# A change to a kernel

A Trainium2 kernel in raw Bass. Each change is traced through the code before it is run; then its result is given, and at the end why.

## The inputs

From the reference program:

~~~python
D_MODEL = 1024
BATCH = 1
SEQ = 256
DEPTH = 2
GRID_W = 64
CTX_LEN = 256
N_MIXERS = 4
ALPHA = (2 * DEPTH) ** 0.25
BETA = (8 * DEPTH) ** -0.25
LN_EPS = 1e-5
RMS_EPS = 1e-6
NEG_INF = -1e30
ROPE_THETA = 10000.0
Q_BLOCK = 128
F32 = jnp.float32
HGRN_HEADS = 8
HGRN_DK = D_MODEL // HGRN_HEADS
HGRN_DV = D_MODEL // HGRN_HEADS
GLA_CHUNK = 64
SWA_Q_HEADS = 16
SWA_KV_HEADS = 4
SWA_HEAD_DIM = D_MODEL // SWA_Q_HEADS
SWA_WINDOW = 128
NA_HEADS = 16
NA_HEAD_DIM = D_MODEL // NA_HEADS
NA_WIN_ROWS = 8
NA_WIN_COLS = 16
GQA_Q_HEADS = 8
GQA_KV_HEADS = 2
GQA_HEAD_DIM = D_MODEL // GQA_Q_HEADS
PEER_HEADS = 8
PEER_NKEYS = 128
PEER_N = PEER_NKEYS * PEER_NKEYS
PEER_DQ = 256
PEER_TOPK = 16
PEER_CHUNK = 128
kernel_name = 'hybrid_diffusion_hgrn2_swa_natten_gqa_peer'
_drawn_inputs = setup_inputs
def setup_inputs(seed: int = 0) -> dict:
    key = jax.random.key(seed)
    ks = iter(jax.random.split(key, 32))
    nrm = lambda shape, scale: jax.random.normal(next(ks), shape, F32) * scale
    occ = [len(range(m, DEPTH, N_MIXERS)) for m in range(N_MIXERS)]
    d = D_MODEL
    out_scale = d ** -0.5 * BETA
    return {
        'x': nrm((BATCH, SEQ, d), 1.0),
        'c': nrm((BATCH, d), 1.0),
        'ctx': nrm((BATCH, CTX_LEN, d), 1.0),
        'c_ctx': nrm((d,), 1.0),
        'mod_w': nrm((DEPTH, d, 6 * d), d ** -0.5),
        'mod_b': nrm((DEPTH, 6 * d), 0.02),
        'ln_g': 1.0 + nrm((DEPTH, 2, d), 0.02),
        'ln_b': nrm((DEPTH, 2, d), 0.02),
        'peer_wq': nrm((DEPTH, d, PEER_HEADS * PEER_DQ), d ** -0.5),
        'peer_keys': nrm((DEPTH, PEER_HEADS, 2, PEER_NKEYS, PEER_DQ // 2), (PEER_DQ // 2) ** -0.5),
        'peer_u': nrm((DEPTH, PEER_N, d), d ** -0.5),
        'peer_v': nrm((DEPTH, PEER_N, d), BETA),
        'hgrn_w_in': nrm((occ[0], d, 5 * d), d ** -0.5),
        'hgrn_lb_logits': nrm((DEPTH + 1, HGRN_HEADS * HGRN_DK), 0.1),
        'hgrn_norm_g': 1.0 + nrm((occ[0], HGRN_DV), 0.02),
        'hgrn_w_out': nrm((occ[0], d, d), out_scale),
        'swa_w_in': nrm((occ[1], d, (SWA_Q_HEADS + 2 * SWA_KV_HEADS) * SWA_HEAD_DIM), d ** -0.5),
        'swa_sink': nrm((occ[1], SWA_Q_HEADS), 0.1),
        'swa_w_out': nrm((occ[1], SWA_Q_HEADS * SWA_HEAD_DIM, d), out_scale),
        'na_w_in': nrm((occ[2], d, 3 * NA_HEADS * NA_HEAD_DIM), d ** -0.5),
        'na_rpb': nrm((occ[2], NA_HEADS, 2 * NA_WIN_ROWS - 1, 2 * NA_WIN_COLS - 1), 0.02),
        'na_w_out': nrm((occ[2], NA_HEADS * NA_HEAD_DIM, d), out_scale),
        'gqa_w_in': nrm((occ[3], d, (GQA_Q_HEADS + 2 * GQA_KV_HEADS) * GQA_HEAD_DIM), d ** -0.5),
        'gqa_q_norm': 1.0 + nrm((occ[3], GQA_HEAD_DIM), 0.02),
        'gqa_k_norm': 1.0 + nrm((occ[3], GQA_HEAD_DIM), 0.02),
        'gqa_w_out': nrm((occ[3], GQA_Q_HEADS * GQA_HEAD_DIM, d), out_scale),
    }
def setup_inputs(seed=0):
    import zlib
    import numpy as np
    out = dict(_drawn_inputs(seed))
    spreads = {}
    factors = {'hgrn_lb_logits': 7.898, 'hgrn_norm_g': 3.844, 'swa_sink': 64.0}
    for name, (base, spread) in spreads.items():
        noise = np.random.default_rng([zlib.crc32(name.encode()), seed]).standard_normal(out[name].shape)
        drawn = base * np.exp(spread * noise) if base else spread * noise
        out[name] = __import__('jax').numpy.asarray(drawn.astype(out[name].dtype))
    for name, factor in factors.items():
        out[name] = (out[name] * factor).astype(out[name].dtype)
    return out
~~~

## The kernel

This version passes the check below. Parts that the changes do not touch are left out, as marked.

~~~python
from contextlib import ExitStack
import numpy as np
import concourse.bass as bass
from concourse import mybir
F32 = mybir.dt.float32
F32R = mybir.dt.float32r
U32 = mybir.dt.uint32
U8 = mybir.dt.uint8
ALU = mybir.AluOpType
ACT = mybir.ActivationFunctionType
AX = mybir.AxisListType
P = 128
D = 1024
KT = D // P
SEQ = 256
CTX = 256
TOK = SEQ + CTX
NB = TOK // P
DEPTH = 2
# ... lines 20 to 24 left out
CHUNKS = 6
# ... lines 26 to 31 left out
RING_G = 4
# ... lines 33 to 40 left out
ACT_T = 3
NK = 128
# ... lines 43 to 47 left out
C_ID, C_IOTA, C_ONE, C_ROT, C_COS, C_SIN, C_MASK = 0, 128, 256, 384, 512, 768, 1024
# ... lines 49 to 51 left out
        self.eng, self.sem, self.base, self.k = eng, sem, 0, 0
# ... lines 53 to 57 left out
    def link(self, ins):
        self.did(ins)
        self.wait()
    def enter(self, i, per):
        self.start = self.base + self.k
        self.base, self.k, self.per = self.start + i * per, 0, per
    def leave(self, n):
        assert self.k == self.per, (self.k, self.per)
        self.base, self.k = self.start + n * self.per, 0
def build(nc, a):
    ctx = ExitStack()
    with ctx:
        def sem(name):
            return ctx.enter_context(nc.semaphore(name))
        def sb(name, shape, dt=F32):
# ... lines 73 to 77 left out
        arena = sb("arena", [P, AW])
        const = sb("const", [P, 384])
        modcol = sb("modcol", [P, DEPTH, 96])
        small = sb("small", [P, 160])
# ... lines 82 to 86 left out
        h_hi, h_lo = h_parts[:, 0, :, :], h_parts[:, 1, :, :]
        p_hi = sb("p_hi", [P, 2, ND_MAX], F32R)
        p_lo = sb("p_lo", [P, 2, ND_MAX], F32R)
        banks = [ctx.enter_context(nc.psum_tensor(f"bank{i}", [P, 512], F32)) for i in range(8)]
# ... lines 91 to 96 left out
        ident = const[:, C_ID:C_ID + P]
        iota = const[:, C_IOTA:C_IOTA + P]
        mean_w = const[:, C_ONE:C_ONE + P]
        W = [0, WSLOT]
        A_HT = 2 * WSLOT
# ... lines 102 to 112 left out
        hT = ar(A_HT, 4096, k=KT, t=TOK)
        oT = ar(A_OT, 4096, k=KT, t=TOK)
        xtok = ar(W[1], 4096, b=NB, d=D)
        A_LN = A_HD + 2048
        ln_x = ar(A_LN, 4096, b=NB, d=D)
        ln_t = ar(A_LN + 4096, 4096, s=4, d=D)
        ln_m = ar(A_LN + 8192, 2048, s=2, d=D)
        ln_g = ar(A_LN + 10240, 1024)
        ln_b = ar(A_LN + 11264, 1024)
        cond = small[:, 0:16].rearrange("p (s k) -> p s k", s=2)
        lb = small[:, 16:24]
        omlb = small[:, 24:32]
        ng = small[:, 32:33]
        lgt = small[:, 33:57].rearrange("p (r h) -> p r h", r=3)
        sink = small[:, 57:73]
        stat = small[:, 73:153]
        neg_half = small[:, 153:154]
# ... lines 130 to 144 left out
        wm_b = sem("mod_sums")
        modT_a = sem("mod_rows_turned")
# ... lines 147 to 150 left out
        mod_c = sem("mod_columns")
        x_in = sem("x_loaded")
        xT_pe = sem("x_transposed")
        hT_done = sem("hT_ready")
        hT_h = sem("hT_high")
# ... lines 156 to 178 left out
        rbc = sem("head_scales_spread")
# ... lines 180 to 186 stand in the diff
        ln_o = sem("ln_finished")
        x_out = sem("x_stored")
        x1T = sem("tokens_transposed")
        h1 = sem("tokens_modulated")
        hh = sem("tokens_high_part")
        hl = sem("tokens_low_part")
# ... lines 193 to 205 left out
        ch_t = sem("choices_transposed")
# ... lines 207 to 213 stand in the diff
        gin_in = [sem(f"gates_loaded{i}") for i in range(2)]
# ... lines 215 to 232 left out
        y_ac = [sem(f"expert_outputs{i}") for i in range(2)]
        qk_pe = sem("swa_projected")
        qk_sb = sem("swa_copied")
# ... lines 236 to 248 left out
        B_HF = 2 * WSLOT
# ... lines 250 to 255 left out
        hf = ar(B_HF, 4096, k=KT, t=TOK)
# ... lines 257 to 280 left out
        oh_j = ar(6144, 2048, s=2, d=D)
# ... lines 282 to 286 left out
        y_tok = ar(B_HF + 5120, 1024)
# ... lines 288 to 291 left out
        WOUT_ORDER = [[(0, 1), (1, 1), (0, 0), (1, 0), (2, 0), (3, 0), (2, 1), (3, 1)], [(0, 1), (0, 0), (1, 0), (1, 1)]]
        Y_BLOCK = [[max(k for k, x in enumerate(o) if x[0] == b) + 1 for b in range(len(o) // 2)] for o in WOUT_ORDER]
# ... lines 294 to 299 left out
        def wt(slot):
            return ar(W[slot], KT * WCOLS, k=KT, n=WCOLS)
        def wh(slot):
            return ar(W[slot], WSLOT, k=KT, n=HCOLS)
        ORDER = ([("head", i) for i in range(HEADS)]
# ... lines 305 to 308 left out
        def tiles8(buf, slot):
            return buf[:, slot, :].rearrange("p (t j) -> p t j", t=8)
# ... lines 311 to 321 left out
        wm = ar(A_HT + 2 * D, 2 * D, s=2, d=D)
# ... lines 323 to 330 stand in the diff
        modT = arena[0:32, A_KC + 512:A_KC + 512 + 2 * P].rearrange("p (s d) -> p s d", s=2)
        def mcol(layer, s, chunk, k):
            n = 2 * (chunk * KT + k) + s
            return modcol[:, layer, n:n + 1]
        def hd(slot, off, n):
            return arena[:, A_HD + slot * HD + off:A_HD + slot * HD + off + n]
        O_Q, O_QD, O_KD, O_C, O_G, O_V, O_AT = 0, 512, 1536, 2560, 4608, 5120, 5632
# ... lines 338 to 350 left out
        CHAIN = FW + BW
# ... lines 352 to 357 left out
        rawq = ar(A_C1 + 1024, 1024, s=2, t=512)
# ... lines 359 to 371 left out
        BLOCKS = [[0, 1, 2, 3], [2, 3]]
        DENSE = [[1, 2, 3], [2, 3]]
        STREAMS = [[0, 1], [1]]
        TS = [slice(0, TOK), slice(256, TOK)]
        DS = [slice(P, TOK), slice(256, TOK)]
        ND = [384, 256]
        H1_BASE = [0, 16]
        PS_BASE = [0, 16]
# ... lines 380 to 385 stand in the diff
        GROUPS = NK // 8
# ... lines 387 to 397 left out
        def _(sp):
            def tile(name, i):
                k = RING[(name, i)]
                s = k % 2
                was, at = ORDER[k - 2]
# ... lines 403 to 448 left out
            def ln_rows(layer, which, streams, base, blocks, src):
                chunk = 2 if which == 0 else 5
                at = (layer * CHUNKS + chunk) * D
                sp.wait_ge(ln_o, base)
# ... lines 453 to 459 stand in the diff
                for i in range(2):
                    tile(["wq0", "wq1"][p], i)
                sp.dma_start(kp.rearrange("p m n -> p (m n)"), a["keys"][p]).then_inc(keys_in, 16)
            def mod_block(i, ring):
                sp.wait_ge(wm_b, i + 1)
                sp.dma_start(ring[:, i % 2, :], a["wm"][i]).then_inc(wm_in[i % 2], 16)
            def x_of(b):
                return a["ctx"][0, b * P:b * P + P, :] if b < 2 else a["x"][0, (b - 2) * P:(b - 1) * P, :]
# ... lines 468 to 474 stand in the diff
                tile(names, 3)
                sp.wait_ge(qw_l, 16 * (p + 1))
                N0, K0, nB = p * PAIRS, KA[p], KA[p] // 8
                def load(name, j, raw, q, done):
                    sp.dma_start(raw[:, q, :], a[name][p, j]).then_inc(done[q], 16)
# ... lines 480 to 507 left out
                at = (CHUNKS + [2, 5][p]) * D
# ... lines 509 to 554 left out
                def ln_row(i):
                    at = CHUNKS * D * p + 5 * D
                    if i < 2:
                        sp.dma_start(ln_m[:, i, :], modd[i, at:at + D].partition_broadcast(P)).then_inc(ln_min, 16)
                    elif i == 2:
                        sp.dma_start(ln_g, a["ln_g"][p, 1].partition_broadcast(P)).then_inc(ln_in, 16)
                    elif i == 3:
                        sp.dma_start(ln_b, a["ln_b"][p, 1].partition_broadcast(P)).then_inc(ln_in, 16)
                    elif i < 6:
                        sp.dma_start(cb_e[:, i - 4, :], cs[i - 4, :].partition_broadcast(P)).then_inc(cb_in, 16)
                def experts_and_row(j, q, N):
                    experts(j, q, N)
# ... lines 567 to 572 stand in the diff
                        group(n, experts)
                    with sp.Fori(8, GROUPS - 1) as n:
# ... lines 575 to 581 stand in the diff
                    if j == NK - 5:
                        sp.wait_ge(p_do[1], 1 + N0 + PAIRS - 4)
                        gates(NK // 4 - 1, 1)
# ... lines 585 to 587 left out
                if p == 0:
# ... lines 589 to 607 stand in the diff
            for i in range(M_WOUT + 2, M_LOOP):
                mod_block(i, wm)
            peer_first(0)
# ... lines 611 to 617 stand in the diff
            peer_first(1)
            peer(1)
            sp.wait_ge(x_out, 32)
        @block.tensor
        def _(pe):
            mm = nc.tensor.matmul
# ... lines 624 to 640 left out
            for i in range(FIRST):
# ... lines 642 to 645 left out
                for k in range(KT):
                    last = mm(banks[i % 2][0:2, :], cond[:, :, k], w[:, k, :], start=(k == 0), stop=(k == KT - 1))
                last.then_inc(mod_pe, 1)
# ... lines 649 to 664 stand in the diff
                    pe.wait_ge(hw_l, 5 * g + (c + 1))
                out = banks[c][:, :]
                for k in range(4 * half, 4 * half + 4):
                    for i, (w, x) in enumerate(((w_hi, h_hi[:, k, :]), (w_hi, h_lo[:, k, :]), (w_lo, h_hi[:, k, :]))):
# ... lines 669 to 770 left out
            pe.wait_ge(mod_c, 2)
# ... lines 772 to 774 left out
            for h in range(HEADS):
                pe.wait_ge(rdiag, h + 1)
                mm(banks[h % 4][:, :], mean_w, rmsdiag(h), start=True, stop=True).then_inc(rbc, 1)
# ... lines 778 to 794 stand in the diff
# ... lines 795 to 797 left out
# ... lines 798 to 803 stand in the diff
# ... lines 804 to 816 left out
                for g in range(16):
                    query_unit(g)
# ... lines 819 to 825 stand in the diff
# ... lines 826 to 855 left out
                with pe.Fori(0, ND[p] // 16) as n:
# ... lines 857 to 867 stand in the diff
                    pe.wait_ge(p_l[q], 1 + N + 1)
                    pe.wait_ge(v_l[q], 1 + N + 1)
                    for b in range(nd):
                        for half in range(2):
# ... lines 872 to 888 left out
                for j in range(NK - 7, NK):
                    if j + 1 < NK:
# ... lines 891 to 898 stand in the diff
                for m in range(4):
# ... lines 900 to 905 stand in the diff
                    pe.wait_ge(qk_sb, n_qk + 1)
                    if n_qk == 0:
                        pe.wait_ge(swa_c, 16)
                    mm(banks[2 + n_qk % 2][:, 0:SEQ], rot, rawq[:, n_qk % 2, 0:SEQ], start=True, stop=True).then_inc(rot_pe, 1)
                    n_qk += 1
            w = arrived("qkv", 2)
            for m in range(2):
                pe.wait_ge(rope, n_qk - 1)
                for k in range(KT):
                    last = mm(banks[n_qk % 2][:, :], wt(w)[:, k, m * P:(m + 1) * P], hT[:, k, :], start=(k == 0), stop=(k == KT - 1))
                last.then_inc(qk_pe, 1)
                pe.wait_ge(qk_sb, n_qk + 1)
                mm(banks[2 + n_qk % 2][:, 0:SEQ], rot, rawq[:, n_qk % 2, CTX:TOK], start=True, stop=True).then_inc(rot_pe, 1)
                n_qk += 1
            for b in range(NB):
                for k in range(KT):
                    last = mm(banks[4 + b // 2][:, (b % 2) * 256:(b % 2 + 1) * 256], hT[:, k, b * P:(b + 1) * P], wt(w)[:, k, 256:512],
# ... lines 923 to 925 left out
            def att_scores(i):
                kv, b = ATT[i // 4]
                j, half, bank = 4 * (kv // 2) + i % 4, kv % 2, banks[i % 4]
                cols = slice(b * P, (b + 1) * P)
# ... lines 930 to 969 left out
        def _(act):
            af_ = nc.scalar.activation
            in_hand(act, ON_ACT)
            act.wait_ge(setup_t, 1)
            af_(cond.rearrange("p s k -> p (s k)"), banks[2][:, 0:16], ACT.Sigmoid).then_inc(setup_a, 1)
# ... lines 975 to 994 stand in the diff
            def sigmoid(g, slot, c):
                off = (O_Q, coff(0) + TOK, coff(0), O_G)[c]
                act.wait_ge(proj, 4 * g + c + 1)
                af_(hd(slot, off, TOK), banks[c][:, :], ACT.Sigmoid).then_inc(sig, 1)
            def values(g, slot, n):
                act.wait_ge(vproj, 2 * g + n)
                af_(hd(slot, O_V, TOK), banks[7][:, :], ACT.Copy).then_inc(vsb, 1)
# ... lines 1002 to 1051 left out
            def peer(p):
                blocks, nd = BLOCKS[p], len(DENSE[p])
                def high_w(g):
                    if g >= 16:
                        return
                    i, m = g // 4, g % 4
                    k = RING[(["wq0", "wq1"][p], i)]
                    if m == 0:
                        act.wait_ge(w_loaded[k % 2], 16 * (k // 2 + 1))
# ... lines 1061 to 1078 stand in the diff
                        high_w(g + 4)
                        act.wait_ge(qw_pe, 16 * p + g + 1)
                        if i or p:
                            act.wait_ge(ps_pe, PS_BASE[p] + len(blocks) * i)
                        af_(qp[:, m, TS[p]], banks[QB[m]][:, TS[p]], ACT.Copy).then_inc(pq_sb, 1)
                    for n, b in enumerate(blocks):
                        act.wait_ge(ps_pe, PS_BASE[p] + len(blocks) * i + n + 1)
                        af_(sc[:, b, 4 * i:4 * i + 4, :].rearrange("p m n -> p (m n)"), banks[4 + n % 2][:, :], ACT.Copy).then_inc(ps_sb, 1)
# ... lines 1087 to 1121 left out
                for n in range(nd):
                    act.wait_ge(ch_t, CH_BASE[p] + n + 1)
                    ins = af_(ijw[:, :, n * P:(n + 1) * P], banks[6 + n % 2][:, 0:3 * P].rearrange("p (c t) -> p c t", c=3), ACT.Copy)
                    ins.then_inc(ch_sb, 1)
                def weigh(q, n):
                    act.wait_ge(coleq[q], n + G_BASE[p] + 1)
                    for t in range(ACT_T):
# ... lines 1129 to 1135 stand in the diff
                        act.wait_ge(g_out[c], 1 + 16 * (SPILLED[p][c] + k))
                    for half in range(2):
                        act.wait_ge(g_pe[q], 1 + 2 * (n + G_BASE[p]) + half + 1)
                        t0 = 16 * (at % 2) + 8 * q + 4 * half
                        dst = gb[:, c, :, t0:t0 + 4, :].rearrange("p j t f -> p t j f")
                        af_(dst, banks[2 * q + half][:, :].rearrange("p (t j f) -> p t j f", t=4, f=4), ACT.Copy).then_inc(g_sb[q], 1)
# ... lines 1142 to 1172 left out
                for j in range(K0):
                    raw, done = (v_raw, v_in) if j % 4 < 2 else (u_raw, u_in)
                    step(j % 2, j // 2 + N0, (j + 1) % 2, (j + 1) // 2 + N0, j + 1 >= K0, False, raw, done, N0 + K0 // 4 + j // 4)
                step(0, K0 // 2 + N0, 1, K0 // 2 + N0, more=K0 > 0)
                if p == 0:
# ... lines 1178 to 1180 left out
                    af_(p_tok, s_tok, ACT.Gelu_apprx_tanh).then_inc(dots_a, 1)
# ... lines 1182 to 1185 left out
                        steps8(n)
# ... lines 1187 to 1193 stand in the diff
                    act.wait_ge(rope, i - 1)
                n = SEQ if i < 8 else TOK
                af_(rawq[:, i % 2, 0:n], banks[i % 2][:, 0:n], ACT.Copy).then_inc(qk_sb, 1)
            act.wait_ge(qk_pe, 14)
            for i in range(2):
                ins = af_(v1[:, 2 * i:2 * i + 2, :].rearrange("p b c -> p (b c)"), banks[4 + i][:, :], ACT.Copy)
            ins.then_inc(qk_sb, 1)
            def exponentials(i):
                G, x = i // 4, i % 4
                st = stat[:, (G % 2) * 20:(G % 2) * 20 + 20]
# ... lines 1204 to 1225 left out
        def _(dve):
# ... lines 1227 to 1335 left out
            def states(h, slot):
# ... lines 1337 to 1339 left out
                for d in range(2):
                    dve.wait_ge(ds, 1 + 2 * h + d + 1)
                    for i in range(3):
# ... lines 1343 to 1345 left out
                        else:
                            ins = V.scalar_tensor_tensor(STr[:, 3 * d + i, :], STr[:, 3 * d + i - 1, :], decay(d, CHAIN[3 * d + i]), src, ALU.mult, ALU.add)
# ... lines 1348 to 1384 left out
            for h in range(HEADS):
                if h >= 2:
                    dve.wait_ge(rbc, h - 1)
                V.tensor_tensor(rmsdiag(h).rearrange("p (b t) -> p b t", b=NB), ident.unsqueeze(1).broadcast_to([P, NB, P]),
                                stat[:, h * NB:(h + 1) * NB].unsqueeze(2).broadcast_to([P, NB, P]), ALU.mult).then_inc(rdiag, 1)
                if h:
                    dve.wait_ge(rbc, h)
# ... lines 1392 to 1398 stand in the diff
                    if y_need:
                        dve.wait_ge(y_pe, y_need[i])
                    for half in range(2):
# ... lines 1402 to 1408 stand in the diff
                        did(V.bn_stats(st[:, 6 * half:6 * half + 6], ln_x[:, b, 512 * half:512 * half + 512]))
                    st_.wait()
                    link(V.bn_aggr(st[:, 12:14], st[:, 0:12]))
                    link(V.tensor_scalar(st[:, 15:16], st[:, 12:13], -1.0, None, ALU.mult))
                    V.tensor_scalar(st[:, 13:14], st[:, 13:14], LN_EPS, None, ALU.add).then_inc(ln_v, 1)
                def back(i, b):
# ... lines 1415 to 1434 stand in the diff
                          lambda v, i, x: V.match_replace(x, v[:, 0:8], x, LOWEST),
                          lambda v, i, x: V.max(v[:, 8:16], x),
                          lambda v, i, x: V.max_index(i[:, 8:16], v[:, 8:16], x))
                for stage in stages:
# ... lines 1439 to 1452 stand in the diff
                    dve.wait_ge(wm_b, 2 + M_LOOP)
                    m = modcol[:, 1, 2 * KT:4 * KT]
                    V.tensor_scalar(m, m, 1.0, None, ALU.add).then_inc(mod_c, 1)
# ... lines 1456 to 1628 left out
                    dve.wait_ge(p_cols, 8)
# ... lines 1630 to 1636 stand in the diff
                        elif j + 1 in TAIL_M:
# ... lines 1638 to 1644 stand in the diff
                    dve.wait_ge(wm_b, 2 + M_ALL)
# ... lines 1646 to 1655 stand in the diff
            link(V.tensor_copy(ident_r, ident))
# ... lines 1657 to 1678 left out
            def maxima(G):
                kv = ATT[G][0]
                st = stat[:, (G % 2) * 20:(G % 2) * 20 + 20]
# ... lines 1682 to 1690 left out
            def normalise(G):
                st = stat[:, (G % 2) * 20:(G % 2) * 20 + 20]
# ... lines 1693 to 1704 left out
            for G in range(8):
                normalise(G)
                if G < 7:
                    maxima(G + 1)
# ... lines 1709 to 1716 stand in the diff
            def norms(base, blocks):
# ... lines 1718 to 1724 stand in the diff
            G.tensor_tensor(ms, ms, neg_half.broadcast_to([P, HEADS * NB]), ALU.pow).then_inc(rms_p, 1)
            norms(0, range(4))
            def peer(p):
                for i in range(4):
                    w = wt(RING[(["wq0", "wq1"][p], i)] % 2)
                    for m in range(4):
                        pool.wait_ge(qw_h, 16 * p + 4 * i + m + 1)
                        hi, lo = weight_parts(m)
                        G.tensor_tensor(lo, w[:, :, m * P:(m + 1) * P], hi, ALU.subtract).then_inc(qw_l, 1)
                for j in range(KA[p]):
                    q, N = j % 2, p * PAIRS + j // 2
                    lo, raw, hi = (u_lo, u_raw, u_hi) if j % 4 < 2 else (v_lo, v_raw, v_hi)
                    pool.wait_ge(u_h[q], N + 1)
                    G.tensor_tensor(lo[:, q, :], raw[:, q, :], hi[:, q, :], ALU.subtract).then_inc(u_l[q], 1)
                pool.wait_ge(ch_sb, CH_BASE[p] + len(DENSE[p]))
                with pool.Fori(0, ND[p] // 16) as n:
                    for q in range(2):
# ... lines 1742 to 1748 stand in the diff
                    for x in range(2 * PH * TOPK):
                        c = x % RING_G
                        if x >= RING_G:
                            pool.wait_ge(row_use[c], x // RING_G)
                        G.indirect_dma_start(rows[:, c, :], None, a["ug"] if x < PH * TOPK else a["v"].rearrange("l j i d -> (l j i) d"),
                                             bass.IndirectOffsetOnAxis(ap=rowno[:, x // (PH * TOPK), x % (PH * TOPK):x % (PH * TOPK) + 1], axis=0)
                                             ).then_inc(row_in[c], 16)
                norms(LN_BASE[p], BLOCKS[p])
# ... lines 1757 to 1788 left out
def kernel(**inputs):
# ... lines 1790 to 1804 left out
    whd = tiles(w5[:, [0, 2, 3, 4, 1]].transpose(0, 2, 1, 3).reshape(D, HEADS * HCOLS), HCOLS)
    u = x["peer_u"].reshape(DEPTH, P, NK, KT, P).transpose(0, 2, 4, 3, 1).reshape(DEPTH, NK, P, D)
    v = x["peer_v"].reshape(DEPTH, P, NK, D).transpose(0, 2, 1, 3)
# ... lines 1808 to 1817 stand in the diff
    args = {k[3:]: nc.dram_tensor(k, v.shape, mybir.dt.from_np(v.dtype), kind="ExternalInput").ap() for k, v in arrays.items()}
    args["out"] = nc.dram_tensor("out", (1, SEQ, D), F32, kind="ExternalOutput").ap()
# ... lines 1820 to 1822 left out
~~~

## The check

Each version is built for the chip and then run in the instruction-level simulator with its race detector on. The run must end, and the outputs must be finite and agree with the reference within bounds. A version can fail by a data race, a semaphore race, a deadlock, NaN or inf, wrong values, a read of memory that it has not written, or a refusal by the build. The simulator fills memory that was never written with NaN and refuses most reads of bytes that still belong to an earlier tile.

## Change 1, to the kernel above

~~~diff
--- before.py
+++ after.py
@@ -180,7 +180,10 @@
         onorm = sem("head_normalised")
         ln_in = sem("ln_rows_loaded")
         ln_min = sem("ln_modulation_loaded")
-        ln_res = [sem(f"ln_residual_loaded{i}") for i in range(NB)]
+        ln_res = sem("ln_residuals_loaded")
+        ln_q = sem("ln_inverse_deviations")
+        ln_n = sem("ln_rows_normalised")
+        lncol_in = sem("ln_columns_loaded")
         y_pe = sem("mixer_output")
         ln_v = sem("ln_variances")
         ln_p = sem("ln_scales")
@@ -207,7 +210,8 @@
         ch_sb = sem("choices_copied")
         onehot = [sem(f"onehots{i}") for i in range(2)]
         coleq = [sem(f"column_onehots{i}") for i in range(2)]
-        colw = [sem(f"columns_weighed{i}") for i in range(2)]
+        colw_a = sem("columns_weighed_act")
+        colw_p = sem("columns_weighed_pool")
         g_pe = [sem(f"gate_products{i}") for i in range(2)]
         g_sb = [sem(f"gates_stored{i}") for i in range(2)]
         g_out = [sem(f"gates_written{i}") for i in range(2)]
@@ -323,8 +327,12 @@
         wm_out = v_parts[:, 1, :]
         BLOCKS_M = 4
         TAIL_M = [122, 123, 125, 127]
+        TAIL_A = [0, 2, 4, 7, 9, 12, 15, 16]
         sums = small[:, 113:113 + 2 * BLOCKS_M]
         few = small[:, 113:118]
+        folded = small[:, 121:137].rearrange("p (k s) -> p k s", s=2)
+        lncol = modcol[:, 0, 0:32].rearrange("p (x k) -> p x k", x=4)
+        lncol1 = modcol[:, 0, 32:48].rearrange("p (x k) -> p x k", x=2)
         M_WOUT, M_NORM, M_LOOP, M_ALL = 32, 40, 48, 80
         spare = ar(A_KC + 768, D)
         cb_e, wm_e, spare_e = ar(A_HD, 2 * D, s=2, d=D), ar(A_LN + 4096, 2 * D, s=2, d=D), ar(A_LN + 6144, D)
@@ -380,6 +388,7 @@
         CH_BASE = [0, 3]
         G_BASE = [0, 24]
         LN_BASE = [4, 10]
+        LN_DONE = [4, 8]
         PAIRS = NK // 2
         SPILLS = [[6, 7], [4, 5]]
         SPILLED = [[0, 0], SPILLS[0]]
@@ -453,7 +462,7 @@
                 for s in streams:
                     sp.dma_start(ln_m[:, s, :], modd[s, at:at + D].partition_broadcast(P)).then_inc(ln_min, 16)
                 for b in blocks:
-                    sp.dma_start(ln_x[:, b, :], src(b)).then_inc(ln_res[b], 16)
+                    sp.dma_start(ln_x[:, b, :], src(b)).then_inc(ln_res, 16)
                 sp.dma_start(ln_g, a["ln_g"][layer, which].partition_broadcast(P)).then_inc(ln_in, 16)
                 sp.dma_start(ln_b, a["ln_b"][layer, which].partition_broadcast(P)).then_inc(ln_in, 16)
             def peer_first(p):
@@ -468,7 +477,7 @@
             def peer(p):
                 names = ["wq0", "wq1"][p]
                 if p == 0:
-                    sp.wait_ge(ln_o, 4)
+                    sp.wait_ge(ln_v, 4)
                     for x, chunk in enumerate((4, 3)):
                         sp.dma_start(ln_m[:, x, :], modd[0, chunk * D:(chunk + 1) * D].partition_broadcast(P)).then_inc(tok_rows, 16)
                 tile(names, 2)
@@ -567,6 +576,7 @@
                     ln_row((j - 2) % 8)
                 if p == 0:
                     sp.wait_ge(tok_done, 1)
+                    sp.wait_ge(ln_o, 4)
                     sp.wait_ge(mod1_out, 16)
                     group(nB, experts_and_row)
                     with sp.Fori(nB + 1, 8) as n:
@@ -575,7 +585,7 @@
                         group(n, experts, mods=True)
                 else:
                     sp.wait_ge(mod1_out, 32)
-                    ln_rows(p, 1, STREAMS[p], LN_BASE[p], [], x_of)
+                    ln_rows(p, 1, STREAMS[p], LN_DONE[p], [], x_of)
                     with sp.Fori(nB, GROUPS - 1) as n:
                         group(n, experts)
                 for j in range(NK - 6, NK):
@@ -589,19 +599,21 @@
                     sp.wait_ge(y_ac[1], 1 + PAIRS)
                     for i in range(2):
                         tile("qkv", i)
-                    sp.wait_ge(ln_o, 8)
+                    sp.wait_ge(xT_pe, 2 * KT)
                 else:
                     for k, b in enumerate(BLOCKS[p]):
-                        sp.wait_ge(ln_o, LN_BASE[p] + k + 1)
+                        sp.wait_ge(ln_o, LN_DONE[p] + k + 1)
                         sp.dma_start(a["out"][0, (b - 2) * P:(b - 1) * P, :], ln_x[:, b, :]).then_inc(x_out, 16)
             for i in range(2):
                 tile("wout0", i)
+            sp.dma_start(modcol[:, 0, 0:32], a["lncol"][:, 0:32]).then_inc(lncol_in, 16)
             sp.wait_ge(y_done, 1 + HEADS)
             sp.wait_ge(modT_a, 1)
             for s in range(2):
                 rows = modd[s, 2 * D:CHUNKS * D].rearrange("(x d) -> x d", d=P)
                 sp.dma_start(rows, modT[:, s, :]).then_inc(mod_out, 16)
             sp.wait_ge(mod_out, 32)
+            sp.dma_start(modcol[:, 0, 32:48], a["lncol"][:, 32:48]).then_inc(lncol_in, 16)
             for i in range(M_WOUT, M_WOUT + 2):
                 mod_block(i, wm)
             ln_rows(0, 0, [0, 1], 0, range(4), x_of)
@@ -611,7 +623,7 @@
             peer(0)
             sp.dma_start(c1, a["const"][:, C_KEEP:C_ALL]).then_inc(swa_c, 16)
             tile("qkv", 2)
-            ln_rows(1, 0, [1], 8, [], x_of)
+            ln_rows(1, 0, [1], 6, [], x_of)
             for i in range(2):
                 tile("wout1", i)
             sp.wait_ge(at_o, 8)
@@ -649,16 +661,14 @@
                 if i:
                     mod_turn(i - 1)
             mod_turn(FIRST - 1)
-            def transpose_x(layer, need, src):
-                pe.wait_ge(x_in, need)
-                for k in range(KT):
-                    if k >= 2:
-                        pe.wait_ge(hT_done, 2 * (8 * layer + k - 1))
-                    for b in range(NB):
-                        last = nc.tensor.transpose(banks[k % 2][:, b * P:(b + 1) * P], src[:, b, k * P:(k + 1) * P], ident)
-                    last.then_inc(xT_pe, 1)
-                pe.wait_ge(hT_done, 16 * (layer + 1))
-            transpose_x(0, 64, xtok)
+            pe.wait_ge(x_in, 64)
+            for k in range(KT):
+                if k >= 2:
+                    pe.wait_ge(hT_done, 2 * (k - 1))
+                for b in range(NB):
+                    last = nc.tensor.transpose(banks[k % 2][:, b * P:(b + 1) * P], xtok[:, b, k * P:(k + 1) * P], ident)
+                last.then_inc(xT_pe, 1)
+            pe.wait_ge(hT_done, 2 * KT)
             def proj_piece(g, c, half):
                 w_hi, w_lo = weight_parts(c % 2)
                 if half == 0:
@@ -778,17 +788,19 @@
             pe.wait_ge(onorm, HEADS)
             pe.wait_ge(modT_a, 1)
             mixer_out("wout0", oT, WOUT_ORDER[0])
+            def turn_normalised(base, streams, made, made_base, done):
+                for x, stream in enumerate(streams):
+                    pe.wait_ge(ln_n, base + 2 * x + 2)
+                    for k in range(KT):
+                        if x or k >= 2:
+                            pe.wait_ge(made, made_base + KT * x + k - 1)
+                        for i in range(2):
+                            at = (2 * stream + i) * P
+                            last = nc.tensor.transpose(banks[k % 2][:, at:at + P], ln_t[:, 2 * x + i, k * P:(k + 1) * P], ident)
+                        last.then_inc(done, 1)
             def peer(p):
                 blocks, nd = BLOCKS[p], len(DENSE[p])
-                per = len(STREAMS[p])
-                pe.wait_ge(ln_o, LN_BASE[p])
-                for k in range(KT):
-                    if k >= 2:
-                        pe.wait_ge(h1, H1_BASE[p] + per * (k - 1))
-                    for b in blocks:
-                        last = nc.tensor.transpose(banks[k % 2][:, b * P:(b + 1) * P], ln_x[:, b, k * P:(k + 1) * P], ident)
-                    last.then_inc(x1T, 1)
-                pe.wait_ge(hl, 8 * (p + 1))
+                turn_normalised(LN_BASE[p] - 4 * (1 - p), STREAMS[p], h1, H1_BASE[p], x1T)
                 def query_unit(g):
                     i, m = g // 4, g % 4
                     if g >= 4:
@@ -798,6 +810,8 @@
                     out = banks[QB[m]][:, TS[p]]
                     n3 = 0
                     for k in range(KT):
+                        if g == 0:
+                            pe.wait_ge(hl, 8 * p + k + 1)
                         for w, h in ((w_hi, h_hi), (w_hi, h_lo), (w_lo, h_hi)):
                             last = mm(out, w[:, k, :], h[:, k, TS[p]], start=(n3 == 0), stop=(n3 == 3 * KT - 1))
                             n3 += 1
@@ -819,7 +833,7 @@
                     if g % 4 == 0 and g:
                         key_scores(g // 4 - 1)
                 key_scores(3)
-                pe.wait_ge(mod_c, 3 + p)
+                pe.wait_ge(mod_c, [4, 6][p])
                 pe.wait_ge(pq_sb, 16 * (p + 1))
                 at = 16 * [2, 5][p]
                 nc.tensor.transpose(banks[6][0:8, 0:P], modcol[:, 1, at + 1:at + 16:2], ident).then_inc(mod_t, 1)
@@ -857,11 +871,13 @@
                     for q in range(2):
                         N = n + G_BASE[p]
                         pe.wait_ge(onehot[q], N + 1)
-                        pe.wait_ge(colw[q], 2 * N + 2)
+                        pe.wait_ge(colw_a, 2 * N + (q + 1))
                         pe.wait_ge(g_sb[q], 1 + 2 * N)
                         for half in range(2):
                             for t in range(4 * half, 4 * half + 4):
                                 out = banks[2 * q + half][:, (t % 4) * NK:(t % 4 + 1) * NK]
+                                if t == ACT_T:
+                                    pe.wait_ge(colw_p, 2 * N + (q + 1))
                                 last = mm(out, tiles8(oh_i, q)[:, t, :], tiles8(oh_j, q)[:, t, :], start=True, stop=True)
                             last.then_inc(g_pe[q], 1)
                 def outputs(q, N, first, final):
@@ -891,8 +907,7 @@
                         scores((j + 1) % 2, (j + 1) // 2 + N0)
                     outputs(j % 2, j // 2 + N0, False, j == NK - 1)
             peer(0)
-            pe.wait_ge(ln_o, 8)
-            transpose_x(1, 64, ln_x)
+            turn_normalised(4, [0, 1], hT_done, 2 * KT, xT_pe)
             n_qk = 0
             for i in range(2):
                 w = arrived("qkv", i)
@@ -900,6 +915,8 @@
                     if n_qk >= 2:
                         pe.wait_ge(rope, n_qk - 1)
                     for k in range(KT):
+                        if n_qk == 0:
+                            pe.wait_ge(hT_done, 3 * KT + k + 1)
                         last = mm(banks[n_qk % 2][:, 0:SEQ], wt(w)[:, k, m * P:(m + 1) * P], hT[:, k, CTX:TOK],
                                   start=(k == 0), stop=(k == KT - 1))
                     last.then_inc(qk_pe, 1)
@@ -975,20 +992,27 @@
             af_(condrow, condraw, ACT.Sigmoid).then_inc(setup_a, 1)
             act.wait_ge(setup_v, 2)
             af_(lgt, lgt, ACT.Exp).then_inc(setup_a, 1)
-            def modulate_x(layer):
-                act.wait_ge(mod_c, 1 + 2 * layer)
+            def modulate_x():
+                act.wait_ge(mod_c, 1)
                 for k in range(KT):
-                    act.wait_ge(xT_pe, 8 * layer + k + 1)
+                    act.wait_ge(xT_pe, k + 1)
                     for s in range(2):
                         cols = slice(s * CTX, (s + 1) * CTX)
                         af_(hT[:, k, cols], banks[k % 2][:, cols], ACT.Identity,
-                            scale=mcol(layer, s, 1, k), bias=mcol(layer, s, 0, k)).then_inc(hT_done, 1)
-                    if layer == 0:
-                        act.wait_ge(hT_done, 2 * (k + 1))
-                        af_(h_hi[:, k, :], hT[:, k, :], ACT.Copy).then_inc(hT_h, 1)
+                            scale=mcol(0, s, 1, k), bias=mcol(0, s, 0, k)).then_inc(hT_done, 1)
+                    act.wait_ge(hT_done, 2 * (k + 1))
+                    af_(h_hi[:, k, :], hT[:, k, :], ACT.Copy).then_inc(hT_h, 1)
+            def normalise_row(base, i, b):
+                st = stat[:, i * 20:i * 20 + 20]
+                act.wait_ge(ln_p, base + i + 1)
+                af_(ln_t[:, i, :], ln_x[:, b, :], ACT.Identity, scale=st[:, 14:15], bias=st[:, 16:17]).then_inc(ln_n, 1)
+            def modulate(layer, k, s, out, chunk, done):
+                cols = slice(s * CTX, (s + 1) * CTX)
+                af_(out[:, k, cols], banks[k % 2][:, cols], ACT.Identity,
+                    scale=mcol(layer, s, chunk + 1, k), bias=mcol(layer, s, chunk, k)).then_inc(done, 1)
             def high_w(slot, c):
                 af_(weight_parts(VAL if c == 4 else c % 2)[0], wh(slot)[:, :, c * P:(c + 1) * P], ACT.Copy).then_inc(hw_h, 1)
-            modulate_x(0)
+            modulate_x()
             act.wait_ge(w_loaded[0], 16)
             for c in range(2):
                 high_w(0, c)
@@ -1061,18 +1085,33 @@
                     if i:
                         act.wait_ge(qw_pe, 16 * p + g - 3)
                     af_(weight_parts(m)[0], wt(k % 2)[:, :, m * P:(m + 1) * P], ACT.Copy).then_inc(qw_h, 1)
-                for g in range(4):
-                    high_w(g)
-                act.wait_ge(mod_c, 2 + 2 * p)
-                for k in range(KT):
-                    act.wait_ge(x1T, 8 * p + k + 1)
-                    for s in STREAMS[p]:
-                        cols = slice(s * CTX, (s + 1) * CTX)
-                        af_(hf[:, k, cols], banks[k % 2][:, cols], ACT.Identity,
-                            scale=mcol(p, s, 4, k), bias=mcol(p, s, 3, k)).then_inc(h1, 1)
-                for k in range(KT):
-                    act.wait_ge(h1, H1_BASE[p] + len(STREAMS[p]) * (k + 1))
-                    af_(h_hi[:, k, TS[p]], hf[:, k, TS[p]], ACT.Copy).then_inc(hh, 1)
+                base, tail = [0, 8][p], KT * (1 - p)
+                if p == 0:
+                    for i in range(2):
+                        normalise_row(base, i, i)
+                    act.wait_ge(mod_c, 3)
+                    for k in range(KT):
+                        act.wait_ge(x1T, k + 1)
+                        modulate(0, k, 0, hf, 3, h1)
+                    high_w(0)
+                    high_w(1)
+                    normalise_row(base, 2, 2)
+                    high_w(2)
+                    high_w(3)
+                    normalise_row(base, 3, 3)
+                else:
+                    for g in range(4):
+                        high_w(g)
+                    act.wait_ge(mod_c, 6)
+                    for i in range(2):
+                        normalise_row(base, i, 2 + i)
+                for k in range(KT + 1):
+                    if k < KT:
+                        act.wait_ge(x1T, 16 * p + tail + k + 1)
+                        modulate(p, k, 1, hf, 3, h1)
+                    if k:
+                        act.wait_ge(h1, H1_BASE[p] + tail + k)
+                        af_(h_hi[:, k - 1, TS[p]], hf[:, k - 1, TS[p]], ACT.Copy).then_inc(hh, 1)
                 for i in range(4):
                     for m in range(4):
                         g = 4 * i + m
@@ -1129,7 +1168,7 @@
                         at = 16 * n + (8 * q + t)
                         w_t = ijw[:, 2, at:at + 1] if isinstance(n, int) else ijw[:, 2, bass.ds(at, 1)]
                         ins = af_(tiles8(oh_j, q)[:, t, :], tiles8(oh_j, q)[:, t, :], ACT.Copy, scale=w_t)
-                    ins.then_inc(colw[q], 1)
+                    ins.then_inc(colw_a, 1)
                 def store(q, n, at, k):
                     c = at // 2
                     if q == 0 and at % 2 == 0:
@@ -1187,7 +1226,14 @@
                 for j in range(NK - 7, NK):
                     step(j % 2, j // 2 + N0, (j + 1) % 2, (j + 1) // 2 + N0, more=(j + 1 < NK))
             peer(0)
-            modulate_x(1)
+            for s in range(2):
+                for i in range(2 * s, 2 * s + 2):
+                    normalise_row(4, i, i)
+                if s == 0:
+                    act.wait_ge(mod_c, 5)
+                for k in range(KT):
+                    act.wait_ge(xT_pe, KT + KT * s + k + 1)
+                    modulate(1, k, s, hT, 0, hT_done)
             for i in range(10):
                 act.wait_ge(qk_pe, i + 1)
                 if i >= 2:
@@ -1392,7 +1438,7 @@
                     V.tensor_tensor(oT[:, h - 1, :], banks[(h - 1) % 4][:, :], oT[:, h - 1, :], ALU.mult).then_inc(onorm, 1)
             dve.wait_ge(rbc, HEADS)
             V.tensor_tensor(oT[:, HEADS - 1, :], banks[(HEADS - 1) % 4][:, :], oT[:, HEADS - 1, :], ALU.mult).then_inc(onorm, 1)
-            def norms(call, base, blocks, ysrc, stream, y_need=None):
+            def norms(call, base, blocks, ysrc, stream, y_need=None, kept=None):
                 dve.wait_ge(ln_min, [32, 64, 80, 96][call])
                 def front(i, b):
                     st = stat[:, (i % 4) * 20:(i % 4) * 20 + 20]
@@ -1402,7 +1448,7 @@
                         cols = slice(512 * half, 512 * half + 512)
                         did(V.tensor_tensor(ln_t[:, i % 4, cols], ysrc(i, half), ln_m[:, stream(b), cols], ALU.mult))
                     if call == 0:
-                        dve.wait_ge(ln_res[b], 16)
+                        dve.wait_ge(ln_res, 64)
                     st_.wait()
                     link(V.scalar_tensor_tensor(ln_x[:, b, :], ln_x[:, b, :], ALPHA, ln_t[:, i % 4, :], ALU.mult, ALU.add))
                     for half in range(2):
@@ -1415,20 +1461,37 @@
                     st = stat[:, (i % 4) * 20:(i % 4) * 20 + 20]
                     if i == 0:
                         dve.wait_ge(ln_in, 32 * (call + 1))
-                    link(V.scalar_tensor_tensor(ln_t[:, i % 4, :], ln_x[:, b, :], st[:, 15:16], ln_g, ALU.add, ALU.mult))
+                    if call < 3:
+                        dve.wait_ge(ln_n, base + i + 1)
+                    link(V.scalar_tensor_tensor(ln_x[:, b, :], ln_x[:, b, :], st[:, 15:16], ln_g, ALU.add, ALU.mult))
                     dve.wait_ge(ln_p, base + i + 1)
-                    V.scalar_tensor_tensor(ln_x[:, b, :], ln_t[:, i % 4, :], st[:, 14:15], ln_b, ALU.mult, ALU.add).then_inc(ln_o, 1)
+                    V.scalar_tensor_tensor(ln_x[:, b, :], ln_x[:, b, :], st[:, 14:15], ln_b, ALU.mult, ALU.add).then_inc(ln_o, 1)
                 for i in range(0, len(blocks), 2):
                     if call == 0 and i == 2:
                         for k in range(KT):
                             mod_one(M_NORM + k, cb[:, 1, :], wm, mod_col(2 * KT + k), mod_col(2 * KT + k))
                     front(i, blocks[i])
+                    if call == 1 and i == 0:
+                        dve.wait_ge(y_ac[1], 1 + PAIRS)
                     front(i + 1, blocks[i + 1])
-                    back(i, blocks[i])
-                    back(i + 1, blocks[i + 1])
+                def finish_rows(some):
+                    for i in some:
+                        back(i, blocks[i])
+                return finish_rows
+            def fold(layer, chunk, cols, streams):
+                n = len(streams)
+                m = modcol[:, layer, 16 * chunk:16 * chunk + 32].rearrange("p (c k s) -> p c k s", c=2, s=2)[:, :, :, streams[0]:streams[-1] + 1]
+                g, b = (cols[:, x, :].unsqueeze(2).broadcast_to([P, KT, n]) for x in range(2))
+                t = folded[:, :, 0:n]
+                link(V.tensor_tensor(t, m[:, 1], b, ALU.mult))
+                link(V.tensor_tensor(m[:, 0], m[:, 0], t, ALU.add))
+                V.tensor_tensor(m[:, 1], m[:, 1], g, ALU.mult).then_inc(mod_c, 1)
             for k in range(KT):
                 mod_pair(M_WOUT + k, cb, wm, spare, KT + k)
-            norms(0, 0, list(range(4)), lambda i, half: banks[2 * i + half][:, :], lambda b: b // 2, Y_BLOCK[0])
+            dve.wait_ge(modT_a, 1)
+            dve.wait_ge(lncol_in, 16)
+            fold(0, 3, lncol[:, 0:2], [0, 1])
+            ln0 = norms(0, 0, list(range(4)), lambda i, half: banks[2 * i + half][:, :], lambda b: b // 2, Y_BLOCK[0])
             def top16(rows):
                 stages = (lambda v, i, x: V.max(v[:, 0:8], x),
                           lambda v, i, x: V.max_index(i[:, 0:8], v[:, 0:8], x),
@@ -1439,14 +1502,18 @@
                     for v, i, x in rows:
                         did(stage(v, i, x))
                     st_.wait()
-            def peer(p):
+            def peer(p, finish_rows):
                 blocks, nb = BLOCKS[p], len(BLOCKS[p])
                 b0 = blocks[0]
+                if p == 0:
+                    finish_rows([0, 1])
                 for k in range(KT):
                     dve.wait_ge(hh, 8 * p + k + 1)
                     V.tensor_tensor(h_lo[:, k, TS[p]], hf[:, k, TS[p]], h_hi[:, k, TS[p]], ALU.subtract).then_inc(hl, 1)
+                finish_rows([2, 3] if p == 0 else [0, 1])
                 if p == 0:
                     dve.wait_ge(tok_rows, 32)
+                    dve.wait_ge(ln_o, 4)
                     link(V.tensor_tensor(h_tok, ln_m[:, 0, :], ln_x[:, 0, :], ALU.mult))
                     V.tensor_tensor(h_tok, h_tok, ln_m[:, 1, :], ALU.add).then_inc(tok_done, 1)
                     dve.wait_ge(tok_done, 1)
@@ -1630,7 +1697,7 @@
                 for j in range(NK - 7, NK):
                     step(j, j % 2, j // 2 + N0, gate_in(0, j), (j + 1) % 2, (j + 1) // 2 + N0, more=(j + 1 < NK))
                     if p == 0:
-                        for x in range(2 * (j - NK + 7), 2 * (j - NK + 7) + (2 if j < NK - 1 else 4)):
+                        for x in range(TAIL_A[j - NK + 7], TAIL_A[j - NK + 8]):
                             add_row(GROUPS - 1, x)
                         if j == TAIL_M[0] - 1:
                             mod_pair(M_ALL - 4, cb_e, wm_e, spare_e, KT - 1)
@@ -1638,7 +1705,8 @@
                             x = TAIL_M.index(j + 1)
                             n = [0, 6 * KT - 1, 5 * KT - 2, 5 * KT - 1][x]
                             mod_one(M_ALL - 4 + x, cb_e[:, 1, :], wm_e, mod_col(n), mod_col(n))
-                dve.wait_ge(y_ac[1], 1 + PAIRS * (p + 1))
+                if p:
+                    dve.wait_ge(y_ac[1], 1 + PAIRS * 2)
                 if p == 0:
                     for c in range(RING_G):
                         dve.wait_ge(row_use[c], 64)
@@ -1646,10 +1714,12 @@
                     dve.wait_ge(wm_c, 1 + 3 * 7)
                     m = modcol[:, 1, 8 * KT:10 * KT]
                     V.tensor_scalar(m, m, 1.0, None, ALU.add).then_inc(mod_c, 1)
-                    norms(1, LN_BASE[p], blocks, lambda i, half: banks[2 * i + half][:, :] if i else y_tok[:, 512 * half:512 * half + 512], lambda b: b // 2)
+                    fold(1, 0, lncol[:, 2:4], [0, 1])
+                    norms(1, LN_BASE[p], blocks, lambda i, half: banks[2 * i + half][:, :] if i else y_tok[:, 512 * half:512 * half + 512], lambda b: b // 2)([2, 3])
+                    fold(1, 3, lncol1, [1])
                 else:
-                    norms(3, LN_BASE[p], blocks, lambda i, half: banks[2 + 2 * i + half][:, :], lambda b: 1)
-            peer(0)
+                    norms(3, LN_BASE[p], blocks, lambda i, half: banks[2 + 2 * i + half][:, :], lambda b: 1)([0, 1])
+            peer(0, ln0)
             dve.wait_ge(swa_c, 16)
             for half in range(2):
                 did(V.tensor_reduce(half_rows[:, half:half + 1], ident[:, half * SWA_D:(half + 1) * SWA_D], AX.X, ALU.add))
@@ -1709,8 +1779,8 @@
                 if G:
                     out_copy(G - 1)
             out_copy(7)
-            norms(2, 8, [2, 3], lambda i, half: banks[2 * i + half][:, :], lambda b: 1, [8 + y for y in Y_BLOCK[1]])
-            peer(1)
+            ln2 = norms(2, 8, [2, 3], lambda i, half: banks[2 * i + half][:, :], lambda b: 1, [8 + y for y in Y_BLOCK[1]])
+            peer(1, ln2)
         @block.gpsimd
         def _(pool):
             G = nc.gpsimd
@@ -1718,7 +1788,9 @@
                 for i in range(len(blocks)):
                     st = stat[:, (i % 4) * 20:(i % 4) * 20 + 20]
                     pool.wait_ge(ln_v, base + i + 1)
-                    G.tensor_tensor(st[:, 14:15], st[:, 13:14], neg_half, ALU.pow).then_inc(ln_p, 1)
+                    G.tensor_tensor(st[:, 14:15], st[:, 13:14], neg_half, ALU.pow).then_inc(ln_q, 1)
+                    pool.wait_ge(ln_q, base + i + 1)
+                    G.tensor_tensor(st[:, 16:17], st[:, 15:16], st[:, 14:15], ALU.mult).then_inc(ln_p, 1)
             pool.wait_ge(setup_v, 2)
             pool.wait_ge(ms_a, 1 + HEADS)
             ms = stat[:, 0:HEADS * NB]
@@ -1742,7 +1814,7 @@
                         m = 8 - ACT_T
                         pool.wait_ge(coleq[q], n + G_BASE[p] + 1)
                         w_t = ijw[:, 2, bass.ds(16 * n + (8 * q + ACT_T), m)].unsqueeze(2).broadcast_to([P, m, NK])
-                        G.tensor_tensor(tiles8(oh_j, q)[:, ACT_T:8, :], tiles8(oh_j, q)[:, ACT_T:8, :], w_t, ALU.mult).then_inc(colw[q], 1)
+                        G.tensor_tensor(tiles8(oh_j, q)[:, ACT_T:8, :], tiles8(oh_j, q)[:, ACT_T:8, :], w_t, ALU.mult).then_inc(colw_p, 1)
                 if p == 0:
                     pool.wait_ge(idx_ok, 1)
                     pool.wait_ge(g_out[0], 1 + 16 * SPILLS[0][0])
@@ -1808,10 +1880,11 @@
     wm = [x["mod_w"][l].T.reshape(CHUNKS, KT, P, D) for l in range(DEPTH)]
     late = np.stack([wm[1][0], wm[1][5], wm[1][3:5].reshape(KT, 2, P, D)[:, 0], wm[1][3:5].reshape(KT, 2, P, D)[:, 1]], axis=1)
     wm = np.concatenate([wm[0][2:].reshape(-1, P, D), wm[1][1], wm[1][2], late.reshape(4 * KT, P, D)])
+    lncol = np.stack([x[n][l, w].reshape(KT, P).T for l, w in ((0, 0), (0, 1), (1, 0)) for n in ("ln_g", "ln_b")], axis=1).reshape(P, 6 * KT)
     keys = x["peer_keys"].transpose(0, 4, 1, 2, 3).reshape(DEPTH, P, 16 * NK)
     const, lvlmask = constants()
     arrays = {"x": x["x"], "ctx": x["ctx"], "c": x["c"], "c_ctx": x["c_ctx"], "mod_b": x["mod_b"], "ln_g": x["ln_g"],
-              "ln_b": x["ln_b"], "lb": x["hgrn_lb_logits"], "ng": x["hgrn_norm_g"], "sink": x["swa_sink"][0],
+              "ln_b": x["ln_b"], "lncol": lncol, "lb": x["hgrn_lb_logits"], "ng": x["hgrn_norm_g"], "sink": x["swa_sink"][0],
               "wst": wst, "wm": wm, "whd": whd, "u": u, "ug": x["peer_u"][0], "v": v, "keys": keys, "const": const, "lvlmask": lvlmask}
     arrays = {"in_" + k: np.ascontiguousarray(v) for k, v in arrays.items()}
     nc = bacc.Bacc("TRN2", target_bir_lowering=False, num_devices=1)
~~~

### Trace

1. The hunks, in order.
- Semaphores: `ln_res` becomes one semaphore; `ln_q`, `ln_n`, `lncol_in` are new; `colw` splits into `colw_a` and `colw_p`.
- Names: `TAIL_A`, `folded` (small 121:137), `lncol` (modcol layer 0, 0:32), `lncol1` (32:48), `LN_DONE`.
- SP: residual loads, `ln_v` for `ln_o`, added or changed `ln_o` waits, and two `lncol` DMAs.
- PE: `turn_normalised` replaces the transposes of `ln_x`, and the gate products wait separately.
- ACT: `normalise_row` fills `ln_t`, `modulate` fills `hf`/`hT`, and peer is reordered.
- DVE: `norms` is split into fronts and `finish_rows`, and `fold` rewrites modcol.
- Pool: the pow, then a product into `st[:, 16:17]`.
- Host: array `lncol`, [P, 48].

2. `ln_res`. Four DMAs add 16 each and DVE waits `dve.wait_ge(ln_res, 64)` in call 0. The other `ln_rows` calls pass `[]` for blocks. The wait asks for the whole total, so no mixture of partial counts satisfies it early.

3. `colw_a`, `colw_p`. Each trip of n adds one per q on each engine. At N=0 PE waits 1 then 2, at N=23 it waits 47 and 48, and p=1 starts at N=24 with 49. Tiles t=0..2 come from ACT and t=3..7 from Pool; the Pool wait stands at `t == ACT_T`, before the first Pool tile. This closes on those printed counts; the order of the `weigh` calls is left out.

4. `lncol_in`. SP issues `modcol[:, 0, 0:32]` with 16. It then waits on `y_done`, `modT_a` and `mod_out`, and issues `modcol[:, 0, 32:48]` with 16 on the same semaphore. DVE waits only `dve.wait_ge(lncol_in, 16)`. Does anything make the first DMA complete before the second may increment? SP never waits on `lncol_in`. `y_done` and `modT_a` come from compute engines, and `mod_out` counts two other DMAs. DVE's wait does not gate the second DMA either: SP needs nothing that follows it.

The Trainium skill's page on DMA says that two DMAs in flight which share one semaphore can fill each other's count, since each of up to 16 engines posts its own +1, and that same-queue DMAs are not ordered in completion. So 16 can be made of, say, 10 from the first and 6 from the second, while part of columns 0:32 has not landed. That is a wait which different increments can meet.

5. `lncol1`. `fold(1, 3, lncol1, [1])` reads columns 32:48. No wait for 32 on `lncol_in` exists. Through `lncol_in` the read is not ordered with the DMA's write, at the end of DVE's peer(0).

6. Overwriting modcol layer 0. Columns 0:32 are chunks 0 and 1, last read by `modulate_x`; the DMA follows the `wout0` tile loads, whose slot waits are in left-out lines. Columns 32:48 are chunk 2, read by PE before `modT_a`, which SP awaits. `fold(0, 3)` changes chunks 3 and 4 after DVE's `modT_a` wait, so the rows stored to `modd` stay unfolded.

7. `folded`. Columns 121:137 overlap stat rows 2 (113:133) and 3 (133:153). The first two folds stand before their norms. The third follows `back` for rows 2 and 3, which waits `ln_n` 7 and 8, so ACT has read columns 127 and 129. No overlap with `sums` (113:121).

8. `mod_c`. The old waits put two increments in layer 0. The new order is fold(0,3)=3, chunk 1 plus one=4, chunk 4 plus one=5, fold(1,0)=6, fold(1,3)=7. ACT waits 5 before using fold(1,0), one short. Is the fold still ordered? ACT first passes `ln_p` 6, fed by `ln_v` 6, which DVE issues after the fold. The skill calls the VectorE queue strict FIFO, so the loose count is covered by that chain. The wait of 6 in peer(1) is covered likewise by `ln_p` 10.

9. `ln_p`/`ln_q` on Pool. The product reads -mean (linked before `ln_v`) and the pow result, after `pool.wait_ge(ln_q, base + i + 1)`. Counts run 4, 8, 10, 12. The operands are SBUF, so legal for Pool.

10. In-place `ln_x`. `back` waits `ln_n` before overwriting a row that ACT reads, and `h_tok` waits `ln_o` 4. SP reloads `ln_m` after `ln_v` 4, when every front has read it, and waits `ln_o` 4 before reloading `ln_g` and `ln_b`. These close.

11. The removed `pe.wait_ge(ln_o, LN_BASE[p])` in peer(0). `hf` is `ar(B_HF, 4096)` with `B_HF = 2 * WSLOT`, which equals `A_HT`. `wm` is `ar(A_HT + 2 * D, 2 * D)`, so `hf[:, 4:8]` lies on `wm`. DVE runs `mod_one(M_NORM + k, cb[:, 1, :], wm, ...)` after front(1) and before front(2), and SP fills `wm` for those blocks. ACT now needs only `ln_p` 2, `mod_c` 3 and `x1T`, and PE needs only `ln_n` 2. At k=4 ACT writes `hf[:, 4, 0:256]` with no printed wait for the remaining `wm` blocks. Formerly `ln_o` 4 came after all of them. This is a data race on the printed lines.

12. `turn_normalised` counts. p=0: base 0, waits `ln_n` 2 and 4, correct. Between layers: base 4, waits 6 and 8, correct. p=1: `LN_BASE[p] - 4 * (1 - p)` is 10, so PE waits `ln_n` 12. Increments total 4 + 4 + 2 = 10. PE never passes, ACT waits on `x1T`, and DVE waits on `hh`: a certain hang, if the run reaches peer(1).

13. `TAIL_A`. Ranges 0-2, 2-4, 4-7, 7-9, 9-12, 12-15, 15-16 cover 16 rows, and the index reaches 7 of 8 entries. `y_ac[1]` is now awaited before front(1), the first front to read banks in call 1; front(0) reads `y_tok`, completed under the `row_use` waits.

14. Weighing. The earliest fault is the `lncol_in` wait of 16 fed by two unordered DMAs, met by DVE before norms(0). The `hf`/`wm` race follows in peer(0), and the hang in peer(1) is last though certain. The version does not pass. A semaphore race is the likeliest first report; if the detector lets that wait through, a data race follows.

Verdict before the run: it fails with a semaphore race (chance of passing: 2 in 100).

### Result

The version failed with a data race.

~~~text
RaceCondition: Single-core race (core 0)
WRITE(arena) without proper synchronization with prior op READ(arena) which is DVE instruction #625, but this WRITE is only synchronized with DVE instructions through #610.
Prior Instruction I-10343 : DVE TENSOR_TENSOR_REDUCE wait:S[mod_rows_loaded1]>=384 out=[dt.float32@arena_set+13312:[[34552, 128], [1, 1024]], dt.float32@modcol_set+143:[[192, 128], [1, 1]]] in=[dt.float32@arena_set+13312:[[34552, 128], [1, 1024]], dt.float32@arena_set+11264:[[34552, 128], [1, 1024]], dt.float32@modcol_set+143:[[192, 128], [1, 1]], 1] isa_opcode=174 verify=True op_name=TENSOR_TENSOR_REDUCE rd1_en=True subdim=0 shape=CustomDveShape.TTSS imm2=0.0 row=1 perf_max=0 stateful=False 
Current Instruction I-7139 : ACT Activation wait:S[tokens_transposed]>=3 out=[dt.float32@arena_set+11264:[[34552, 128], [1, 256]]] in=[dt.float32@bank0_set:[[512, 128], [1, 256]], dt.float32@modcol_set+52:[[192, 128], [1, 1]], dt.float32@modcol_set+68:[[192, 128], [1, 1]], 0] func=ActivationFunctionType.Identity  update:S[tokens_modulated]++1
~~~

## Trying a fix

Step 11's early `hf` write: ACT's k=2 (`tokens_transposed` >= 3) writes at 11264, where DVE #625, `mod_one(M_NORM + 7)`, still reads `cb[:, 1, :]`; its `wm` block is at 13312. ACT is ordered only through #610. Steps 4, 5 and 12 are mended too.

~~~diff
--- before.py
+++ after.py
@@ -801,5 +801,5 @@
             def peer(p):
                 blocks, nd = BLOCKS[p], len(DENSE[p])
-                turn_normalised(LN_BASE[p] - 4 * (1 - p), STREAMS[p], h1, H1_BASE[p], x1T)
+                turn_normalised(8 * p, STREAMS[p], h1, H1_BASE[p], x1T)
                 def query_unit(g):
                     i, m = g // 4, g % 4
@@ -1091,4 +1091,5 @@
                         normalise_row(base, i, i)
                     act.wait_ge(mod_c, 3)
+                    act.wait_ge(wm_b, 2 + M_LOOP)
                     for k in range(KT):
                         act.wait_ge(x1T, k + 1)
@@ -1490,5 +1491,5 @@
                 mod_pair(M_WOUT + k, cb, wm, spare, KT + k)
             dve.wait_ge(modT_a, 1)
-            dve.wait_ge(lncol_in, 16)
+            dve.wait_ge(lncol_in, 32)
             fold(0, 3, lncol[:, 0:2], [0, 1])
             ln0 = norms(0, 0, list(range(4)), lambda i, half: banks[2 * i + half][:, :], lambda b: b // 2, Y_BLOCK[0])
~~~

ACT now waits for all 48 blocks, the count DVE itself awaits later; those blocks need nothing from this loop. Waiting for 32 on `lncol_in` covers both column loads, which SP issues before the blocks DVE has already used. PE in peer(1) waits `ln_n` 10, the total. The main risk is a hidden overlap in left-out arena names or in the banks `QB`, and SP's `xT_pe` 16 before `c1`. Chance of passing: 71 in 100.

The patched version failed with a data race.

~~~text
PsumBankConflict: PSUM bank conflict (core 0): Activation READ(bank0) and the earlier PE WRITE(bank0) both use PSUM bank 0, partitions 0-31, and nothing orders them: the earlier instruction is PE instruction #7933 and engine Activation is only synchronized with PE instructions through #7925. Two engines may not access one 2048-byte PSUM bank within the same 32-partition quadrant at the same time, reads included and whether or not their bytes overlap (here partitions 0-127 on PE and 0-127 on Activation): the bank is one single-ported RAM per partition and the hardware does not arbitrate. On trn2 the NEFF runs to completion and NRT reports TRAINIUM_NC_ERROR_TYPE_PSUM_COLLISION (NRT_EXEC_COMPLETED_WITH_ERR, code 1004), a colliding read can return corrupted data and a colliding Activation or DVE write is mostly dropped; measured for every pairing of a PE write, an Activation read or write and a DVE read or write in one block, clean across quadrants and across banks. Order the two with a semaphore wait, or put them on different banks. (neuron-cc's scheduler fences such pairs, in a pass co
~~~

### A second try, on top of the first

The first fault is gone and another that it hid shows; the message is cut in its last parenthesis and prints neither instruction. The counts fit the layer-1 turn: bank 0 at k=6, stream 1. If ACT is synchronised through k=6's last transpose, #7925, then k=7's two are #7926 and #7927, and the first `qkv` product's k=0 to 5 are #7928 to #7933. The hunk's `3 * KT + k + 1` guards only the `hT` column: at `hT_done` 30 PE writes `banks[0]` while ACT still has k=6 to read there. The old full wait came first. PE must wait for 31, bank 0's last read, then 32 for k=7. Moving the product would need other readers of that bank changed, likely in left-out lines. Later products follow in PE order.

~~~diff
--- before.py
+++ after.py
@@ -917,5 +917,5 @@
                     for k in range(KT):
                         if n_qk == 0:
-                            pe.wait_ge(hT_done, 3 * KT + k + 1)
+                            pe.wait_ge(hT_done, max(4 * KT - 1, 3 * KT + k + 1))
                         last = mm(banks[n_qk % 2][:, 0:SEQ], wt(w)[:, k, m * P:(m + 1) * P], hT[:, k, CTX:TOK],
                                   start=(k == 0), stop=(k == KT - 1))
~~~

`hT_done` reaches 32 from `modulate_x` and the new loop, 16 each, and ACT's k=6 and k=7 need only transposes already issued, so 31 cannot deadlock. It orders the first product after every read of bank 0, and 32 orders the next after bank 1. What remains is peer(1), not yet reached, and attention buffers that formerly followed `ln_o` 8. The query banks have the same shape, but peer(0) appears to have run through them. Chance of passing: 77 in 100.

The patched version passed the check.

The pass bears out both orders: ACT after the eight sums, PE after bank 0's last read (not run on a chip). The `lncol_in` 32 and `8 * p` hunks were not tested alone. The patch gives up little of the overlap of the first `qkv` product with stream 1's modulation: the last `hT_done` wait in `turn_normalised` already holds the product to 30, and now it waits for 31. Try 1's `cb` has a left-out definition; its place is read from the address 11264 in the first message. Try 2 guessed at left-out readers; the printed reader is `af_(rawq[:, i % 2, 0:n], banks[i % 2][:, 0:n], ACT.Copy)`.

## Why change 1 failed

Engines run in parallel and only semaphores order them, says the Trainium skill's overview. Before the change `pe.wait_ge(ln_o, LN_BASE[p])` put the eight `M_NORM` sums ahead of ACT's writes to `hf`, since `ln_o` 4 follows them in DVE's queue. On a chip ACT could overwrite `cb` or `wm` under DVE's read and spoil layer 1 modulation columns.

The second rule is the PSUM page's: two engines may not use one bank in the same quadrant at once, so a wait per `hT` column is not enough. `pe.wait_ge(hT_done, 16 * (layer + 1))` kept PE off bank 0 before.

The trace in hindsight. Step 11 found the missing order, but placed it at `hf[:, 4, 0:256]` on `wm`; the check met it earlier, at k=2, on the buffer below `wm`, whose definition is not printed.

Step 14 ranked step 4 first. The failing version's run got past `dve.wait_ge(lncol_in, 16)` with no report, since ACT's write needs `mod_c` 3, which follows that wait. Step 4 dismissed `mod_out` too soon. An increment that a wait does not count is safe when it is ordered after the wait or after the increments that the wait counted. By the DMA page a semaphore increment lands only after every earlier write of its DMA engine. The two `mod_out` DMAs follow the first column load in SP's queue, and with 32 rows against its 128 partitions all three use 16 engines. So `mod_out` 32, which SP awaits, puts the first load's increments before the second load. The patched version awaits 32, which also answers step 5.

Step 12's hang is real by count (12 awaited, 10 made; not run); `8 * p` removes it.

No step tested `banks[n_qk % 2]` at `n_qk == 0`. The last `hT_done` wait in `turn_normalised` is 30 (16 + 8 + 7 − 1), which already meets the finer waits of 25 to 30, so six matmuls could go into bank 0 before ACT read k=6 there. The first try left this standing.

To carry over. When a coarse wait is replaced by finer ones so that work starts earlier, list every instruction the old wait followed in its producer's queue, and check each buffer aliased with the new early writes, and each PSUM bank they reuse, against them. Before calling a shared count mixed, ask whether the other increments are ordered after the wait or after the increments that it counts.
